# A change to a kernel

A Trainium2 kernel in Tile. Each change is traced through the code before it is run; then its result is given, and at the end why.

## The inputs

From the reference program:

~~~python
D_MODEL = 2048
BATCH = 1
SEQ = 512
DEPTH = 1
HEAD_DIM = 128
A_Q_HEADS = 8
A_KV_HEADS = 2
A_GROUP = A_Q_HEADS // A_KV_HEADS
WINDOW = 128
A_BLOCK = 128
B_HEADS = 8
GRID_W = 64
WIN_H = 8
WIN_W = 16
Q_COL_BLOCK = 16
K_COL_SPAN = Q_COL_BLOCK + WIN_W
D_FF = 5632
CONV_W = 3
ROPE_THETA = 10000.0
EPS = 1e-6
NEG = -1e30
A_Q_DIM = A_Q_HEADS * HEAD_DIM
A_KV_DIM = A_KV_HEADS * HEAD_DIM
B_DIM = B_HEADS * HEAD_DIM
IN_SPLITS = [A_Q_DIM, A_KV_DIM, A_KV_DIM, B_DIM, B_DIM, B_DIM, D_MODEL, D_MODEL]
IN_COLS = sum(IN_SPLITS)
kernel_name = "hybrid_window_gqa_natten_convglu"
_drawn_inputs = setup_inputs
def setup_inputs(seed: int = 0) -> dict:
    key = jax.random.key(seed)
    ks = jax.random.split(key, 20)
    f32 = jnp.float32
    def nrm(k, shape, scale):
        return jax.random.normal(k, shape, f32) * scale
    L = DEPTH
    return {
        "x": jax.random.normal(ks[0], (BATCH, SEQ, D_MODEL), f32),
        "norm_mix": 1.0 + nrm(ks[1], (L, D_MODEL), 0.02),
        "w_in": nrm(ks[2], (L, D_MODEL, IN_COLS), D_MODEL ** -0.5),
        "a_q_norm": 1.0 + nrm(ks[3], (L, HEAD_DIM), 0.02),
        "a_k_norm": 1.0 + nrm(ks[4], (L, HEAD_DIM), 0.02),
        "a_sink": nrm(ks[5], (L, A_Q_HEADS), 0.5),
        "b_q_norm": 1.0 + nrm(ks[6], (L, HEAD_DIM), 0.02),
        "b_k_norm": 1.0 + nrm(ks[7], (L, HEAD_DIM), 0.02),
        "b_rpb": nrm(ks[8], (L, B_HEADS, 2 * WIN_H - 1, 2 * WIN_W - 1), 0.1),
        "w_branch_a": nrm(ks[9], (L, A_Q_DIM, D_MODEL), A_Q_DIM ** -0.5),
        "w_branch_b": nrm(ks[10], (L, B_DIM, D_MODEL), B_DIM ** -0.5),
        "w_out": nrm(ks[11], (L, D_MODEL, D_MODEL), D_MODEL ** -0.5),
        "norm_ffn": 1.0 + nrm(ks[12], (L, D_MODEL), 0.02),
        "w_up": nrm(ks[13], (L, D_MODEL, 2 * D_FF), D_MODEL ** -0.5),
        "conv_w": nrm(ks[14], (L, CONV_W, 2 * D_FF), CONV_W ** -0.5),
        "conv_b": nrm(ks[15], (L, 2 * D_FF), 0.01),
        "w_down": nrm(ks[16], (L, D_FF, D_MODEL), D_FF ** -0.5),
    }
def setup_inputs(seed=0):
    import zlib
    import numpy as np
    out = dict(_drawn_inputs(seed))
    spreads = {}
    factors = {'norm_mix': 8.0,
     'a_q_norm': 8.0,
     'a_k_norm': 8.0,
     'a_sink': 8.0,
     'b_q_norm': 8.0,
     'b_k_norm': 8.0,
     'b_rpb': 6.726,
     'norm_ffn': 3.904,
     'conv_b': 7.769}
    for name, (base, spread) in spreads.items():
        noise = np.random.default_rng([zlib.crc32(name.encode()), seed]).standard_normal(out[name].shape)
        drawn = base * np.exp(spread * noise) if base else spread * noise
        out[name] = __import__('jax').numpy.asarray(drawn.astype(out[name].dtype))
    for name, factor in factors.items():
        out[name] = (out[name] * factor).astype(out[name].dtype)
    return out
~~~

## The kernel

This version passes the check below. Parts that the changes do not touch are left out, as marked.

~~~python
import math
from collections import deque
from contextlib import ExitStack
from functools import partial
import concourse.bass as bass
import concourse.tile as tile
from concourse import mybir
from concourse.masks import make_identity
from concourse._compat import with_exitstack
F32 = mybir.dt.float32
F32R = mybir.dt.float32r
AF = mybir.ActivationFunctionType
ALU = mybir.AluOpType
AX = mybir.AxisListType
PSUM = bass.MemoryType.PSUM
P = 128
D = 2048
S = 512
NT = S // P
KD = D // P
D_FF = 5632
HD = 128
EPS = 1e-6
ISQ = 1.0 / math.sqrt(HD)
KEPT = (("gffn", 16), ("conv_w", 264), ("conv_b", 88))
SMALLS = (("gqb", 1), ("gkb", 1), ("sink", 8), ("gqa", 128), ("gka", 128),
          ("cos", 256), ("sin", 256), ("mask_a", 384), ("mask_b", 112))
N_SLOTS, N_P, N_TR, AHEAD = 56, 8, 4, 400
ATTENTION_RATE, RATE = 1.25, 3
UP_EARLY = (0, 1)
READY = (2, 4, 6, 9, 12, 15, 16, 16)
C_QA, C_KVA, C_QB, C_KB, C_VB, C_GA, C_GB = 0, 1024, 1536, 2560, 3584, 4608, 6656
@with_exitstack
def trunk_kernel(
    ctx: ExitStack,
    tc: tile.TileContext,
    x_t, w_in, w_branch_a, w_branch_b, w_out, w_up, w_down,
    norm_mix, small_in, bias_b,
    out,
):
    nc = tc.nc
    pool = lambda name, bufs, **kw: ctx.enter_context(tc.tile_pool(name=name, bufs=bufs, **kw))
    const = pool("const", 1)
    big = pool("big", 1)
    tmp = pool("tmp", 1)
    small = pool("small", 4)
    pool("edge", 1, side="right").tile([P, 8], F32, tag="edge", name="edge")
    wst_ctx, att_ctx = ExitStack(), ExitStack()
    wst = wst_ctx.enter_context(
        tc.tile_pool(name="wst", bufs=3, side="right", reuse_waits="tile"))
    attp = lambda name, bufs, **kw: att_ctx.enter_context(tc.tile_pool(name=name, bufs=bufs, **kw))
    att = attp("att", 1)
    banks = {
        "mm": attp("pmm", 4, space=PSUM),
        "tr": attp("ptr", N_TR, space=PSUM),
    }
    def slot(dt=F32):
        return big.tile([P, S], dt, tag="s", name="s", bufs=N_SLOTS)
    def scratch():
        return tmp.tile([P, S], F32, tag="t", name="t", bufs=4)
    def bank(tag):
        return banks[tag].tile([P, S], F32, tag=tag, name=tag)
    def dma(dst, src):
        tc.keep_in_program_order(nc.sync.dma_start(dst, src))
    def mm(o, l, r, start, stop):
        nc.tensor.matmul(o, l, r, start=start, stop=stop, skip_group_check=True)
    gmix = const.tile([P, KD], F32, tag="gmix", name="gmix")
    dma(gmix, norm_mix)
    warm = const.tile([P, 1], F32, tag="warm", name="warm")
    nc.vector.memset(warm, 0.0)
    nc.scalar.activation(warm, warm, AF.Square)
    ident = const.tile([P, P], F32, tag="ident", name="ident")
    make_identity(nc, ident)
    mhalf = const.tile([P, 16], F32, tag="mhalf", name="mhalf")
    nc.gpsimd.memset(mhalf, -0.5)
    ones = const.tile([P, P], F32, tag="ones", name="ones")
    nc.gpsimd.memset(ones, 1.0)
    nsink = const.tile([P, 8], F32, tag="nsink", name="nsink")
    n_kept = sum(width for _, width in KEPT)
    smalls = const.tile([P, n_kept], F32, tag="smalls", name="smalls")
    masks = att.tile([P, small_in.shape[1] - n_kept], F32, tag="masks", name="masks")
    part = {}
    for held, names in ((smalls, KEPT), (masks, SMALLS)):
        at = 0
        for name, width in names:
            part[name] = held[:, at:at + width]
            at += width
    gffn, gqb, gkb, mb = part["gffn"], part["gqb"], part["gkb"], part["mask_b"]
    gqa, gka, sink_s, ma, cb = part["gqa"], part["gka"], part["sink"], part["mask_a"], part["conv_b"]
    cw = part["conv_w"].rearrange("p (f w) -> p f w", w=3)
    cos_s = part["cos"].rearrange("p (t f) -> p t f", t=NT)
    sin_s = part["sin"].rearrange("p (t f) -> p t f", t=NT)
    def load_smalls():
        dma(smalls, small_in[:, :n_kept])
        dma(masks, small_in[:, n_kept:])
        nc.vector.tensor_scalar(nsink, sink_s, -1.0, None, op0=ALU.mult)
    steps, units, queue = [], [], deque()
    at = {"load": 0, "sums": 0, "prep": 0, "use": 0, "early": 0}
    def step(layout, w, cols, acts, evac, k0=0, nk=KD, before=None, pre=None, post=None, rate=RATE):
        width = sum(n for _, n in cols)
        kpb = 1024 // width
        steps.append(partial(
            run_step, layout, kpb, width, nk, acts, evac, before, pre, post, rate))
        for k in range(0, nk, kpb):
            units.append(Plain(w, k0 + k, kpb, cols))
    class Plain:
        def __init__(self, w, k, kpb, cols):
            self.w, self.k, self.kpb, self.cols = w, k, kpb, cols
        def load(self, pieces=1):
            kpb = self.kpb
            self.raw = wst.tile([P, 1024], F32, tag="raw", name="raw", bufs=3)
            view, c0 = self.raw.rearrange("p (a n) -> p a n", a=kpb), 0
            for c, n in self.cols:
                for a in range(0, kpb, kpb // pieces):
                    b = a + kpb // pieces
                    dma(
                        view[:, a:b, c0:c0 + n],
                        self.w[(self.k + a) * P:(self.k + b) * P, c:c + n].rearrange(
                            "(a p) n -> p a n", p=P))
                c0 += n
        def prep(self, pieces=1):
            self.load(pieces)
            hi = wst.tile([P, 1024], F32R, tag="hi", name="hi", bufs=2)
            lo = wst.tile([P, 1024], F32R, tag="lo", name="lo", bufs=2)
            n = 1024 // pieces
            for c in range(0, 1024, n):
                nc.scalar.copy(hi[:, c:c + n], self.raw[:, c:c + n])
                nc.vector.tensor_tensor(
                    lo[:, c:c + n], self.raw[:, c:c + n], hi[:, c:c + n].bitcast(F32),
                    ALU.subtract)
            self.hi = hi.rearrange("p (a n) -> p a n", a=self.kpb)
            self.lo = lo.rearrange("p (a n) -> p a n", a=self.kpb)
    def prep_to(n, **kw):
        for u in units[at["prep"]:n + 1]:
            if isinstance(u, Product) and "w" not in ffn:
                return
            u.prep(**kw)
            at["prep"] += 1
    def advance():
        prep_to(at["use"] + 1)
        while at["sums"] < len(twins) and twins[at["sums"]].first <= at["use"] + 2:
            if "f" not in ffn:
                return
            twins[at["sums"]].sums()
            at["sums"] += 1
        while at["load"] < len(twins) and twins[at["load"]].first <= at["use"] + 4:
            if at["early"] < len(early):
                break
            twins[at["load"]].load()
            at["load"] += 1
        make_early()
    def next_unit():
        u = units[at["use"]]
        at["use"] += 1
        return u
    def run_queued(n):
        with tc.high_priority(offset=AHEAD):
            for _ in range(min(n, len(queue))):
                queue.popleft()()
    def run_step(layout, kpb, width, nk, acts, evac, before, pre, post, rate):
        if pre:
            pre()
        outs = width // P if layout == "f" else NT
        ps = [bank("mm") for _ in range(outs)]
        for kb in range(nk // kpb):
            if before:
                before(kb)
            u = next_unit()
            hi, lo = u.hi, u.lo
            advance()
            run_queued(int((kb + 1) * rate) - int(kb * rate))
            for o in range(outs):
                for a in range(kpb):
# ... lines 174 to 181 left out
                    mm(dst, lh, rh, k == 0, False)
                    mm(dst, lh, rl, False, False)
                    mm(dst, ll, rh, False, k == nk - 1)
        for o in range(outs):
            evac(o, ps[o])
        if post:
            post()
    last = {}
    def split(src, alloc=slot, g=None):
        hi, lo = alloc(F32R), alloc(F32R)
        if g is None:
            nc.scalar.copy(hi, src)
            nc.vector.tensor_tensor(lo, src, hi.bitcast(F32), ALU.subtract)
        else:
            last["act"] = nc.scalar.activation(hi, src, AF.Copy, scale=g).ins
            last["dve"] = nc.vector.scalar_tensor_tensor(
                lo, src, g, hi.bitcast(F32), op0=ALU.mult, op1=ALU.subtract).ins
        return hi, lo
    def rs_from(ss, n, count):
        nc.vector.tensor_scalar(ss, ss, 1.0 / count, EPS, op0=ALU.mult, op1=ALU.add)
        nc.gpsimd.tensor_tensor(ss, ss, mhalf[:, :n], ALU.pow)
    def square_sum(name, k, src):
        if k == 0:
            sq = sums[name] = tmp.tile([P, S], F32, tag="sq", name="sq", bufs=1)
            nc.scalar.activation(sq, src, AF.Square)
        else:
            one = scratch()
            nc.scalar.activation(one, src, AF.Square)
            nc.vector.tensor_tensor(sums[name], sums[name], one, ALU.add)
    def row_factor(name):
        sq, b = sums[name], bank("tr" if "tr" in banks else "mm")
        for t in range(NT):
            nc.tensor.matmul(b[:, t:t + 1], sq[:, t * P:(t + 1) * P], ones[:, :1],
                             start=True, stop=True)
        rs = const.tile([P, NT], F32, tag="rs" + name, name="rs")
        nc.vector.tensor_scalar(rs, b[:, :NT], 1.0 / D, EPS, op0=ALU.mult, op1=ALU.add)
        nc.gpsimd.tensor_tensor(rs, rs, mhalf[:, :NT], ALU.pow)
        for t in range(NT):
            dg = scratch()[:, :P]
            nc.vector.tensor_scalar(dg, ident, rs[:, t:t + 1], None, op0=ALU.mult)
            nc.tensor.matmul(b[:, t * P:(t + 1) * P], ones, dg, start=True, stop=True)
        row = const.tile([P, S], F32, tag="row", name="row")
        nc.scalar.copy(row, b)
        return rs, row
    hT, h2T, rows, sums = [], [], {}, {}
    xt, squared = [], []
    def load_xT(n):
        for k in range(len(xt), len(xt) + n):
            xt.append(slot())
            dma(xt[k], x_t[k * P:(k + 1) * P])
    def first_loads():
        load_xT(1)
        hT.append(split(xt[0], g=gmix[:, :1]))
        prep_to(0, pieces=2)
        load_xT(1)
        prep_to(1)
        load_xT(4)
    def split_hT(kb):
        done = len(hT)
        for k in range(done, READY[kb]):
            hT.append(split(xt[k], g=gmix[:, k:k + 1]))
        load_xT(min(READY[min(kb + 3, 7)] , KD) - len(xt))
        if kb == 5:
            load_smalls()
        with tc.issue_after(last["act"]), tc.issue_after(last["dve"]):
            for k in range(len(squared), done):
                squared.append(square_sum("m", k, xt[k]))
        if kb == 7:
            rows["rs"], rows["m"] = row_factor("m")
    def head_square(ps, nh, t, sums):
        raw = att.tile([P, 4, HD], F32, tag="qr", name="qr", bufs=5)
        nc.scalar.activation(raw[:, :nh], ps[:, :nh * HD].rearrange("p (h d) -> p h d", d=HD),
                             AF.Copy, scale=rows["rs"][:, t:t + 1])
        sq = scratch().rearrange("p (h d) -> p h d", d=HD)
        nc.scalar.activation(sq[:, :nh], raw[:, :nh], AF.Square)
        rs = sums[:, t, :nh]
        nc.vector.tensor_reduce(rs, sq[:, :nh], AX.X, ALU.add)
        rs_from(rs, nh, HD)
        return raw
    def head_norm(raw, nh, t, sums):
        nc.vector.tensor_tensor(
            raw[:, :nh], raw[:, :nh],
            sums[:, t, :nh].unsqueeze(2).to_broadcast([P, nh, HD]), ALU.mult)
    def rotary(raw, nh, g, t):
        nc.vector.tensor_tensor(
            raw[:, :nh], raw[:, :nh], g.unsqueeze(1).to_broadcast([P, nh, HD]), ALU.mult)
        r4 = raw.rearrange("p h (two f) -> p h two f", two=2)[:, :nh]
        a = scratch().rearrange("p (h two f) -> p h two f", two=2, f=HD // 2)[:, :nh]
        b = scratch().rearrange("p (h two f) -> p h two f", two=2, f=HD // 2)[:, :nh]
        cs = cos_s[:, t].unsqueeze(1).unsqueeze(1).to_broadcast([P, nh, 2, HD // 2])
        sn = sin_s[:, t].unsqueeze(1).unsqueeze(1).to_broadcast([P, nh, 2, HD // 2])
        nc.vector.tensor_tensor(a, r4, cs, ALU.mult)
        nc.vector.tensor_tensor(b, r4, sn, ALU.mult)
        nc.vector.tensor_tensor(r4[:, :, 0], a[:, :, 0], b[:, :, 1], ALU.subtract)
        nc.vector.tensor_tensor(r4[:, :, 1], a[:, :, 1], b[:, :, 0], ALU.add)
    def heads_T(tiles, h, g=None, grid=False):
        b = bank("tr")
        bv = b.rearrange("p (j r c) -> p r j c", j=4, r=8)
        for t in range(NT):
            o = bv[:, 2 * t:2 * t + 2] if grid else b[:, t * P:(t + 1) * P]
            nc.tensor.transpose(o, tiles[t][:, h], ident)
        return split(b, g=g)
    def row_heads(cols, nh, rotate, finish, on_evac=None, then=(), **kw):
        tiles, sums, res = [None] * NT, small.tile([P, NT, 4], F32, tag="rq", name="rq", bufs=3), [None] * nh
        def evac(t, ps):
            if on_evac:
                on_evac(t, ps)
            tiles[t] = head_square(ps, nh, t, sums)
        def rows_of(t):
            head_norm(tiles[t], nh, t, sums)
            if rotate is not None:
                rotary(tiles[t], nh, rotate, t)
        def head(h):
            res[h] = finish(tiles, h)
        def post():
            queue.extend(partial(rows_of, t) for t in range(NT))
            queue.extend(partial(head, h) for h in range(nh))
            queue.extend(then)
        step("t", w_in, cols, hT, evac, post=post, rate=ATTENTION_RATE, **kw)
        return res
    def split_rows(vh, vl, ps, rs):
        nc.scalar.activation(vh, ps, AF.Copy, scale=rs)
        nc.vector.scalar_tensor_tensor(
            vl, ps, rs, vh.bitcast(F32), op0=ALU.mult, op1=ALU.subtract)
    def v_b(pair):
        raws, res = [], [None] * 2
        def evac(m, ps):
            v = att.tile([P, S], F32, tag="v", name="v", bufs=4)
            nc.scalar.copy(
                v.rearrange("p (j r c) -> p j r c", j=4, r=8),
                ps.rearrange("p (r j c) -> p j r c", j=4, r=8))
            raws.append(v)
        def head(h):
            v = raws[h].rearrange("p (j r c) -> p j r c", j=4, r=8)
            nc.vector.tensor_tensor(
                v, v, rows["m"].rearrange("p (r j c) -> p j r c", j=4, r=8), ALU.mult)
            b = bank("tr")
            for j in range(4):
                nc.tensor.transpose(
                    b[:, j * P:(j + 1) * P], raws[h][:, j * P:(j + 1) * P], ident)
            res[h] = split(b)
        step("f", w_in, [(C_VB + pair * 256, 256)], hT, evac,
             post=lambda: queue.extend(partial(head, h) for h in range(2)),
             rate=ATTENTION_RATE)
        return res
    def kq_b(pair, v):
        def finish(tiles, h):
            return heads_T(tiles, h, gqb if h < 2 else gkb, grid=True)
        def run(i):
            behind(attention_b(pair * 2 + i, res[i], res[2 + i], v[i]))
        res = row_heads(
            [(C_QB + pair * 256, 256), (C_KB + pair * 256, 256)], 4, None, finish,
            then=[partial(run, 0), partial(run, 1)] + [behind] * (pair == 3))
    def kv_a(**kw):
        vh, vl = [], []
        def evac_v(t, ps):
            if t % 2 == 0:
                vh.append(slot(F32R))
                vl.append(slot(F32R))
            half = slice((t % 2) * 256, (t % 2) * 256 + 256)
            split_rows(vh[-1][:, half], vl[-1][:, half], ps[:, 256:], rows["rs"][:, t:t + 1])
        k = row_heads([(C_KVA, 512)], 2, gka, heads_T, on_evac=evac_v, **kw)
        return k, (vh, vl)
    def q_a(half, k, v):
        def run(i):
            behind(attention_a(half * 4 + i, res[i], k, v))
        res = row_heads([(C_QA + half * 512, 512)], 4, gqa, heads_T,
                        then=[partial(run, i) for i in range(4)])
    pending = []
    def behind(finish=None):
        if pending:
            pending.pop()()
        if finish:
            pending.append(finish)
    def attention(dst, q, k, v_at, add_bias, sink_h=None, grid=False):
        nm = small.tile([P, 4], F32, tag="nm", name="nm")
        sm = small.tile([P, 4], F32, tag="sm", name="sm")
        pr, spans = [], []
        for j in range(4):
# ... lines 361 to 368 left out
            s = att.tile([P, 384], F32, tag="p", name="p", bufs=N_P)
# ... lines 370 to 379 left out
        if sink_h is not None:
            es = small.tile([P, 4], F32, tag="es", name="es")
            nc.scalar.activation(es, nm, AF.Exp, bias=sink_s[:, sink_h:sink_h + 1])
            nc.vector.tensor_tensor(sm, sm, es, ALU.add)
        rc = small.tile([P, 4], F32, tag="rc", name="rc")
# ... lines 385 to 389 left out
    def attention_out(dst, pr, spans, v_at, grid):
        acc = bank("tr")
        for kt in range(4):
# ... lines 393 to 399 left out
            ph = att.tile([P, 384], F32R, tag="ph", name="ph", bufs=2)
            pl = att.tile([P, 384], F32R, tag="pl", name="pl", bufs=2)
# ... lines 402 to 408 left out
        res = att.tile([P, S], F32, tag="o", name="o", bufs=2)
# ... lines 410 to 416 left out
    def attention_b(h, q, k, v):
        bias = att.tile([P, 384], F32, tag="bias", name="bias", bufs=2)
        dma(bias, bias_b[:, h * 384:(h + 1) * 384])
        def add_bias(j, k0, n, ps, s):
            off = (k0 - j + 1) * P
            m0, nt = ((0, 2), (32, 3), (32, 3), (80, 2))[j]
            nc.vector.scalar_tensor_tensor(
                s, ps, ISQ, bias[:, off:off + n], op0=ALU.mult, op1=ALU.add)
            s4 = s.rearrange("p (i r c) -> p i r c", i=nt, c=16)
            msk = mb[:, m0:m0 + nt * 16].rearrange("p (i c) -> p i c", c=16)
            nc.vector.tensor_tensor(
                s4, s4, msk.unsqueeze(2).to_broadcast([P, nt, 8, 16]), ALU.add)
        return attention(
            out_b[h], q, k,
            lambda kt: (v[0][:, kt * P:(kt + 1) * P], v[1][:, kt * P:(kt + 1) * P]),
            add_bias, grid=True)
    def attention_a(h, q, k, v):
        g = h // 4
        def add_bias(j, k0, n, ps, s):
            off = (k0 - j + 1) * P
            nc.vector.scalar_tensor_tensor(
                s, ps, ISQ, ma[:, off:off + n], op0=ALU.mult, op1=ALU.add)
        def v_at(kt):
            c = (kt % 2) * 256 + g * P
            return v[0][kt // 2][:, c:c + P], v[1][kt // 2][:, c:c + P]
        return attention(out_a[h], q, k[g], v_at, add_bias, sink_h=h)
    dram = pool("dram", 1, space=bass.MemoryType.DRAM)
    out_a = [dram.tile([P, S], F32, name=f"out_a{h}") for h in range(8)]
    out_b = [dram.tile([P, S], F32, name=f"out_b{h}") for h in range(8)]
    ka, va = kv_a(before=split_hT, pre=first_loads)
    q_a(0, ka, va)
    v = v_b(0)
    q_a(1, ka, va)
    for pair in range(4):
        kq_b(pair, v)
        if pair < 3:
            v = v_b(pair + 1)
    ffn, twins, early, made = {}, [], [], deque()
    class Twin:
        def __init__(self, w, d, c, first, kept):
            self.w, self.first = w[d][:, :, :, :, c:c + 256], first
            self.kept = kept and dram.tile([P, 4, 512], F32, name=f"sums{first}")
        def fetch(self, *planes):
            self.f = ffn["f"].tile([P, 7, 512], F32, tag="f", name="f", bufs=2)
            for f, a, h in ((0, 0, 0), (1, 1, 0), (3, 0, 1), (6, 1, 1)):
                if f in planes:
                    dma(self.f[:, f].rearrange("p (b n) -> p b n", b=2), self.w[:, :, a, h])
        def load(self):
            if self.kept:
                self.fetch(0, 1, 6)
                dma(self.f[:, 2:6], self.kept)
            else:
                self.fetch(0, 1, 3, 6)
        def add(self):
            f = self.f
            nc.vector.tensor_tensor(
                f[:, 2:4], f[:, 0:7:6], f[:, 3].unsqueeze(1).to_broadcast([P, 2, 512]), ALU.add)
            nc.vector.tensor_tensor(f[:, 4], f[:, 2], f[:, 6], ALU.add)
            nc.vector.tensor_tensor(f[:, 5], f[:, 4], f[:, 1], ALU.add)
        def sums(self):
            if not self.kept:
                self.add()
        def fetch_all(self):
            self.fetch(0, 1, 3, 6)
        def keep(self):
            nc.gpsimd.dma_start(self.kept, self.f[:, 2:6])
    def make_early():
        at["tick"] = at.get("tick", 0) + 1
        if "f" not in ffn or at["early"] == len(early) and not made:
            return
        if made and made[0][1] == 1:
            made.popleft()[0].keep()
        elif made and made[0][1] == 0 and (len(made) == 2 or at["early"] == len(early)):
            made[0][0].add()
            made[0][1] = 1
            return
        while len(made) < 2 and at["early"] < len(early):
            t = early[at["early"]]
            t.fetch_all()
            made.append([t, 0])
            at["early"] += 1
    class Product:
        def __init__(self, twin, i):
            self.twin, self.s = twin, slice(i * 256, i * 256 + 256)
        def prep(self):
            self.parts = []
            for tag, a, b in (("a", 0, 4), ("b", 4, 7)):
                hi = ffn["w"].tile([P, b - a, 256], F32R, tag="h" + tag, name="wh", bufs=2)
                lo = ffn["w"].tile([P, b - a, 256], F32R, tag="l" + tag, name="wl", bufs=2)
                f = self.twin.f[:, a:b, self.s]
                nc.scalar.copy(hi, f)
                nc.vector.tensor_tensor(lo, f, hi.bitcast(F32), ALU.subtract)
                self.parts += [(hi[:, i], lo[:, i]) for i in range(b - a)]
    def quad(tag):
        return ffn["q"].tile([P, 2, S], F32, tag=tag, name=tag, bufs=2)
    def forms(src):
        y = src.rearrange("p j (t n) -> p (j t) n", t=2)
        t = quad("o").rearrange("p j (t n) -> p (j t) n", t=2)
        nc.vector.tensor_tensor(t[:, 0], y[:, 3], y[:, 1], ALU.subtract)
        nc.vector.tensor_tensor(t[:, 1], y[:, 0], y[:, 1], ALU.subtract)
        nc.vector.tensor_tensor(t[:, 2], t[:, 0], y[:, 0], ALU.add)
        nc.vector.tensor_tensor(t[:, 3], t[:, 2], y[:, 2], ALU.subtract)
        res = []
        for v in (y[:, 0], y[:, 2], t[:, 0], t[:, 1], t[:, 2], y[:, 3], t[:, 3]):
            o = slot(F32R)
            nc.scalar.copy(o[:, :256], v)
            nc.vector.tensor_tensor(o[:, 256:], v, o[:, :256].bitcast(F32), ALU.subtract)
            res.append(o)
        return res
    def products(w, c, pairs, acts, evac, before=None, kept=False):
        def run():
            ps = []
            for i, j in enumerate(pairs):
                if before:
                    before(i)
                u = next_unit()
                for f, (wh, wl) in enumerate(u.parts):
                    if i == 0:
                        ps.append(bank("mm"))
                    a = acts[j][f]
                    for m in range(2):
                        o, s = ps[f][:, m * 256:(m + 1) * 256], slice(m * P, (m + 1) * P)
                        mm(o, wh[:, s], a[:, :256], i == m == 0, False)
                        mm(o, wh[:, s], a[:, 256:], False, False)
                        mm(o, wl[:, s], a[:, :256], False, i == len(pairs) - 1 and m == 1)
                if i == len(pairs) - 1:
                    combine(ps, evac)
                advance()
                run_queued(1)
            if before:
                before(len(pairs))
        steps.append(run)
        v = w.rearrange("(d b a p) (h n) -> d p b a h n", b=2, a=2, p=P, h=2)
        for j in pairs[::2]:
            t = Twin(v, j // 2, c, len(units), kept)
            twins.append(t)
            units.extend(Product(t, i) for i in range(2))
            if kept:
                early.append(t)
    def combine(ps, evac):
        q1, q2, q7, q5, q6, q3, q4 = [p.rearrange("p (m n) -> p m n", m=2) for p in ps]
        v = lambda: scratch().rearrange("p (m n) -> p m n", m=2)
        top, low, p1, u3 = quad("u"), quad("u"), v(), v()
        left, right = slice(0, 256), slice(256, 512)
        nc.scalar.copy(p1, q1)
        nc.vector.tensor_tensor(top[:, :, left], q2, p1, ALU.add)
        nc.vector.tensor_tensor(p1, p1, q6, ALU.subtract)
        nc.vector.scalar_tensor_tensor(u3, q7, -1.0, p1, op0=ALU.mult, op1=ALU.subtract)
        nc.vector.tensor_tensor(low[:, :, right], u3, q5, ALU.subtract)
        nc.vector.tensor_tensor(p1, p1, q5, ALU.add)
        nc.vector.tensor_tensor(top[:, :, right], q3, p1, ALU.add)
        nc.vector.tensor_tensor(low[:, :, left], u3, q4, ALU.subtract)
        evac(top, low)
    def end_attention():
        run_queued(len(queue))
        behind()
        att_ctx.close()
        ffn["f"], ffn["q"] = pool("f", 2), pool("q", 2)
        banks.clear()
        banks["mm"] = pool("pmm2", 8, space=PSUM)
    ra, sg, merged, oa, ob = {}, {}, [None] * KD, [], []
    def gates(c0, base, evac, **kw):
        step("f", w_in, [(c0 + base * P, 512)], hT, lambda m, ps: evac(base + m, ps), **kw)
    def branch(w, m0, acts, evac, **kw):
        step("f", w, [(m0 * P, 512)], acts, lambda m, ps: evac(m0 + m, ps), nk=8, **kw)
    def sigmoid(m, ps, s):
        nc.vector.tensor_tensor(s, ps, rows["m"], ALU.mult)
        nc.scalar.activation(s, s, AF.Sigmoid)
    half = {}
    def slot_of(tag):
        if tag is None:
            return slot()
        if tag not in half:
            half[tag] = quad(tag)
            return half[tag][:, 0]
        return half.pop(tag)[:, 1]
    def gate_first(store):
        def evac(m, ps):
            tag = {2: "u", 3: "o"}.get(m // 4) if store is sg else None
            store[m] = slot_of(tag)
            sigmoid(m, ps, store[m])
        return evac
    def gate_after(m, ps):
        s = scratch()
        sigmoid(m, ps, s)
        nc.vector.tensor_tensor(ra[m], ra[m], s, ALU.mult)
    def evac_a(m, ps):
        if m < 8:
            nc.vector.tensor_tensor(ra[m], ps, ra[m], ALU.mult)
        else:
            ra[m] = slot_of("a" if m < 12 else None)
            nc.scalar.copy(ra[m], ps)
    def evac_b(m, ps):
        s, r = sg[m], ra[m]
        nc.vector.tensor_tensor(s, ps, s, ALU.mult)
        nc.vector.tensor_tensor(r, r, s, ALU.add)
        merged[m] = split(r)
    def split_out(dst, src):
        for o in src:
            t = scratch()
            dma(t, o)
            dst.append(split(t))
    for blk in range(2):
        gates(C_GA, blk * 4, gate_first(ra))
    def before_a():
        end_attention()
        split_out(oa, out_a)
# ... lines 624 to 627 left out
    def before_b(kb):
        if kb >= 4:
            split_out(ob, out_b[2 * kb - 8:2 * kb - 6])
# ... lines 631 to 634 left out
    x2, h2, scaled = [None] * KD, {}, {}
    total = [[dram.tile([P, 2, S], F32, name=f"total{h}{s}") for s in range(4)] for h in range(2)]
    def scale_pair(j):
        scaled[j] = quad("a")
        for i in range(2):
            m = 2 * j + i
            nc.scalar.activation(scaled[j][:, i], x2[m], AF.Copy, scale=gffn[:, m:m + 1])
    def form_pair(j):
        if j not in scaled:
            scale_pair(j)
        h2[j] = forms(scaled.pop(j))
    def project_out(n):
        def pre():
            for m in range(4 * n, 4 * n + 4):
                x2[m] = slot()
                dma(x2[m], x_t[m * P:(m + 1) * P])
        def before(kb):
            if n == 1 and kb in (2, 5):
                form_pair(0 if kb == 2 else 1)
            if n == 2 and kb == 3:
                scale_pair(2)
                scale_pair(3)
            if n == 3 and kb in (2, 4, 6, 7):
                form_pair({2: 2, 4: 3, 6: 4, 7: 5}[kb])
        def evac(o, ps):
            m = 4 * n + o
            nc.vector.tensor_tensor(x2[m], ps, x2[m], ALU.add)
            nc.gpsimd.dma_start(total[m // 8][m % 8 // 2][:, m % 2], x2[m])
            square_sum("f", m, x2[m])
        def post():
            if n == 3:
                wst_ctx.close()
                ffn["w"] = ctx.enter_context(
                    tc.tile_pool(name="w", bufs=2, side="right", reuse_waits="tile"))
                prep_to(at["use"] + 1)
                form_pair(6)
                form_pair(7)
        step("f", w_out, [(n * 512, 512)], merged, evac, pre=pre, before=before, post=post)
    for n in range(4):
        project_out(n)
    pairs_ff = D_FF // 256
    act = [dram.tile([P, 2, S], F32, name=f"act{j}") for j in range(pairs_ff)]
    def conv(u, idx):
        o, before, after = quad("o"), quad("a"), quad("a")
        nc.vector.tensor_tensor(
            u, u, rows["f"].unsqueeze(1).to_broadcast([P, 2, S]), ALU.mult)
        for m in range(2):
            i = idx + m
            nc.scalar.activation(
                o[:, m], u[:, m], AF.Identity, bias=cb[:, i:i + 1], scale=cw[:, i, 1:2])
            nc.scalar.activation(before[:, m], u[:, m], AF.Copy, scale=cw[:, i, 0:1])
            nc.scalar.activation(after[:, m], u[:, m], AF.Copy, scale=cw[:, i, 2:3])
        nc.gpsimd.dma_start(o[:, :, 1:], before[:, :, :S - 1], accum_op=ALU.add)
        nc.gpsimd.dma_start(o[:, :, :S - 1], after[:, :, 1:], accum_op=ALU.add)
        return o
    def up(s):
        def evac(gate, val):
            held = {}
            def gate_part():
                held["g"] = conv(gate, 2 * s)
            def val_part():
                held["v"] = conv(val, 44 + 2 * s)
            def out_part():
                g, v = held["g"], held["v"]
                nc.scalar.activation(g, g, AF.Silu)
                nc.vector.tensor_tensor(v, g, v, ALU.mult)
                nc.gpsimd.dma_start(act[s], v)
            queue.extend((gate_part, lambda: None, lambda: None, val_part,
                          lambda: None, lambda: None, out_part))
        def before(i):
            if s == 0 and i == 5:
                rows["f"] = row_factor("f")[1]
            if s == pairs_ff - 1 and i >= 1:
                form_down(0, i - 1)
        products(w_up, s * 256, range(8), h2, evac, before=before, kept=s in UP_EARLY)
    def down(part, pairs, nxt=()):
        last = not nxt
        skip = len(pairs) - len(nxt)
        for s in range(4):
            old = []
            def evac(top, low, s=s, old=old):
                for h, t in enumerate((top, low)):
                    if not last:
                        nc.gpsimd.dma_start(total[h][s], t, accum_op=ALU.add)
                    else:
                        nc.vector.tensor_tensor(t, t, old[h], ALU.add)
                        m = 8 * h + 2 * s
                        nc.scalar.dma_start(
                            out[m * P:(m + 2) * P].rearrange("(m p) n -> p m n", p=P), t)
            def before(i, s=s, old=old):
                if last and i == len(pairs) - 2:
                    for h in range(2):
                        old.append(quad("a"))
                        dma(old[h], total[h][s])
                if s == 3:
                    for n in FORM[part][i]:
                        form_down(part + 1, n)
            products(w_down, s * 256, pairs, down_forms[part], evac, before=before, kept=True)
    down_forms = {0: {}, 1: {}, 2: {}}
    def form_down(part, j):
        a = quad("a")
        dma(a, act[j])
        down_forms[part][j] = forms(a)
    FORM = {0: [()] + [(8 + i,) for i in range(8)],
            1: [()] + [(16 + i,) for i in range(6)] + [(), ()],
            2: [()] * 9}
    for s in range(pairs_ff):
        up(s)
    down(0, range(0, 8), range(8, 16))
# ... lines 744 to 747 left out
def kernel(**inputs):
# ... lines 749 to 762 left out
    def col_mask(j, t0, t1):
        qc = 16 * j + np.arange(P)[:, None] % 16
        kc = 16 * t0 + np.arange(16 * (t1 - t0))[None, :]
        cs = np.clip(qc - 8, 0, 48)
        return np.where((kc >= cs) & (kc < cs + 16), 0.0, -1e30)
# ... lines 768 to 795 left out
    args = [nc.dram_tensor(n, v.shape, mybir.dt.from_np(v.dtype), kind="ExternalInput").ap()
            for n, v in arrays.items()]
    args.append(nc.dram_tensor("out_x", (D, S), F32, kind="ExternalOutput").ap())
# ... lines 799 to 803 left out
~~~

## The check

Each version is built for the chip and then run in the instruction-level simulator with its race detector on. The run must end, and the outputs must be finite and agree with the reference within bounds. A version can fail by a data race, a semaphore race, a deadlock, NaN or inf, wrong values, a read of memory that it has not written, or a refusal by the build. The simulator fills memory that was never written with NaN and refuses most reads of bytes that still belong to an earlier tile. Tile gives a tile its slot at its first write; tiles of one tag take their slots in the order in which the code first writes them, while other ready work may be reordered; a deadlock over slots is found when the kernel is built.

## Change 1, to the kernel above

~~~diff
--- before.py
+++ after.py
@@ -27,7 +27,6 @@
           ("cos", 256), ("sin", 256), ("mask_a", 384), ("mask_b", 112))
 N_SLOTS, N_P, N_TR, AHEAD = 56, 8, 4, 400
 ATTENTION_RATE, RATE = 1.25, 3
-UP_EARLY = (0, 1)
 READY = (2, 4, 6, 9, 12, 15, 16, 16)
 C_QA, C_KVA, C_QB, C_KB, C_VB, C_GA, C_GB = 0, 1024, 1536, 2560, 3584, 4608, 6656
 @with_exitstack
@@ -42,14 +41,13 @@
     pool = lambda name, bufs, **kw: ctx.enter_context(tc.tile_pool(name=name, bufs=bufs, **kw))
     const = pool("const", 1)
     big = pool("big", 1)
-    tmp = pool("tmp", 1)
     small = pool("small", 4)
     pool("edge", 1, side="right").tile([P, 8], F32, tag="edge", name="edge")
-    wst_ctx, att_ctx = ExitStack(), ExitStack()
-    wst = wst_ctx.enter_context(
-        tc.tile_pool(name="wst", bufs=3, side="right", reuse_waits="tile"))
+    wst_ctx, att_ctx, f_ctx = ExitStack(), ExitStack(), ExitStack()
+    wst = wst_ctx.enter_context(tc.tile_pool(name="wst", bufs=3, reuse_waits="tile"))
     attp = lambda name, bufs, **kw: att_ctx.enter_context(tc.tile_pool(name=name, bufs=bufs, **kw))
-    att = attp("att", 1)
+    att = attp("att", 1, side="right")
+    tmp = {"p": attp("tmp", 1, side="right"), "n": 4}
     banks = {
         "mm": attp("pmm", 4, space=PSUM),
         "tr": attp("ptr", N_TR, space=PSUM),
@@ -57,7 +55,7 @@
     def slot(dt=F32):
         return big.tile([P, S], dt, tag="s", name="s", bufs=N_SLOTS)
     def scratch():
-        return tmp.tile([P, S], F32, tag="t", name="t", bufs=4)
+        return tmp["p"].tile([P, S], F32, tag="t", name="t", bufs=tmp["n"])
     def bank(tag):
         return banks[tag].tile([P, S], F32, tag=tag, name=tag)
     def dma(dst, src):
@@ -95,7 +93,7 @@
         dma(masks, small_in[:, n_kept:])
         nc.vector.tensor_scalar(nsink, sink_s, -1.0, None, op0=ALU.mult)
     steps, units, queue = [], [], deque()
-    at = {"load": 0, "sums": 0, "prep": 0, "use": 0, "early": 0}
+    at = {"load": 0, "sums": 0, "prep": 0, "use": 0}
     def step(layout, w, cols, acts, evac, k0=0, nk=KD, before=None, pre=None, post=None, rate=RATE):
         width = sum(n for _, n in cols)
         kpb = 1024 // width
@@ -138,16 +136,10 @@
             at["prep"] += 1
     def advance():
         prep_to(at["use"] + 1)
-        while at["sums"] < len(twins) and twins[at["sums"]].first <= at["use"] + 2:
-            if "f" not in ffn:
-                return
-            twins[at["sums"]].sums()
-            at["sums"] += 1
-        while at["load"] < len(twins) and twins[at["load"]].first <= at["use"] + 4:
-            if at["early"] < len(early):
-                break
-            twins[at["load"]].load()
-            at["load"] += 1
+        for phase, d in (("sums", 2), ("load", 4 if "single" in ffn else 6)):
+            while at[phase] < len(batches) and batches[at[phase]].ready(phase, at["use"] + d):
+                getattr(batches[at[phase]], phase)()
+                at[phase] += 1
         make_early()
     def next_unit():
         u = units[at["use"]]
@@ -202,7 +194,7 @@
         nc.gpsimd.tensor_tensor(ss, ss, mhalf[:, :n], ALU.pow)
     def square_sum(name, k, src):
         if k == 0:
-            sq = sums[name] = tmp.tile([P, S], F32, tag="sq", name="sq", bufs=1)
+            sq = sums[name] = tmp["p"].tile([P, S], F32, tag="sq", name="sq", bufs=1)
             nc.scalar.activation(sq, src, AF.Square)
         else:
             one = scratch()
@@ -451,79 +443,92 @@
         kq_b(pair, v)
         if pair < 3:
             v = v_b(pair + 1)
-    ffn, twins, early, made = {}, [], [], deque()
+    ffn, batches, early, made = {}, [], [], []
+    keep = tc.keep_in_program_order
     class Twin:
         def __init__(self, w, d, c, first, kept):
             self.w, self.first = w[d][:, :, :, :, c:c + 256], first
             self.kept = kept and dram.tile([P, 4, 512], F32, name=f"sums{first}")
-        def fetch(self, *planes):
-            self.f = ffn["f"].tile([P, 7, 512], F32, tag="f", name="f", bufs=2)
-            for f, a, h in ((0, 0, 0), (1, 1, 0), (3, 0, 1), (6, 1, 1)):
-                if f in planes:
-                    dma(self.f[:, f].rearrange("p (b n) -> p b n", b=2), self.w[:, :, a, h])
+        def ready(self, phase, n):
+            return "f" in ffn and not early and self.first <= n
         def load(self):
-            if self.kept:
-                self.fetch(0, 1, 6)
-                dma(self.f[:, 2:6], self.kept)
+            self.x = ffn["f"].tile([P, 4, 512], F32, tag="x", name="x", bufs=3)
+            for f, (a, h) in enumerate(((0, 0), (1, 0), (1, 1), (0, 1))):
+                dma(self.x[:, f].rearrange("p (b n) -> p b n", b=2), self.w[:, :, a, h])
+        def sums(self):
+            self.s = ffn["f"].tile([P, 3, 512], F32, tag="s", name="sm", bufs=1)
+            x, s = self.x, self.s
+            keep(nc.vector.tensor_tensor(s[:, 1], x[:, 0], x[:, 3], ALU.add))
+            keep(nc.vector.tensor_tensor(x[:, 3], x[:, 3], x[:, 2], ALU.add))
+            keep(nc.vector.tensor_tensor(s[:, 0], s[:, 1], x[:, 2], ALU.add))
+            keep(nc.vector.tensor_tensor(s[:, 2], s[:, 0], x[:, 1], ALU.add))
+        def store(self):
+            nc.gpsimd.dma_start(self.kept[:, 0], self.x[:, 3])
+            nc.gpsimd.dma_start(self.kept[:, 1:], self.s)
+        def part(self, b, i):
+            return (self.s if b else self.x)[:, :, i * 256:i * 256 + 256]
+    class Single:
+        def __init__(self, twin, i):
+            self.twin, self.i, self.first = twin, i, twin.first + i
+        def ready(self, phase, n):
+            return "single" in ffn and self.first <= n
+        def load(self):
+            f = self.f = ffn["f"].tile([P, 7, 256], F32, tag="f", name="f", bufs=4)
+            w = self.twin.w[:, self.i]
+            dma(f[:, 0:2], w[:, :, 0])
+            dma(f[:, 2], w[:, 1, 1])
+            if self.twin.kept is False:
+                dma(f[:, 3], w[:, 0, 1])
             else:
-                self.fetch(0, 1, 3, 6)
-        def add(self):
-            f = self.f
-            nc.vector.tensor_tensor(
-                f[:, 2:4], f[:, 0:7:6], f[:, 3].unsqueeze(1).to_broadcast([P, 2, 512]), ALU.add)
-            nc.vector.tensor_tensor(f[:, 4], f[:, 2], f[:, 6], ALU.add)
-            nc.vector.tensor_tensor(f[:, 5], f[:, 4], f[:, 1], ALU.add)
+                dma(f[:, 3:], self.twin.kept[:, :, self.i * 256:self.i * 256 + 256])
         def sums(self):
-            if not self.kept:
-                self.add()
-        def fetch_all(self):
-            self.fetch(0, 1, 3, 6)
-        def keep(self):
-            nc.gpsimd.dma_start(self.kept, self.f[:, 2:6])
+            if self.twin.kept is False:
+                f = self.f
+                keep(nc.vector.tensor_tensor(f[:, 5], f[:, 0], f[:, 3], ALU.add))
+                keep(nc.vector.tensor_tensor(f[:, 3], f[:, 3], f[:, 2], ALU.add))
+                keep(nc.vector.tensor_tensor(f[:, 4], f[:, 5], f[:, 2], ALU.add))
+                keep(nc.vector.tensor_tensor(f[:, 6], f[:, 4], f[:, 1], ALU.add))
+        def part(self, b, i):
+            return self.f[:, 4:] if b else self.f[:, :4]
     def make_early():
-        at["tick"] = at.get("tick", 0) + 1
-        if "f" not in ffn or at["early"] == len(early) and not made:
+        if "f" not in ffn or not early:
             return
-        if made and made[0][1] == 1:
-            made.popleft()[0].keep()
-        elif made and made[0][1] == 0 and (len(made) == 2 or at["early"] == len(early)):
-            made[0][0].add()
-            made[0][1] = 1
-            return
-        while len(made) < 2 and at["early"] < len(early):
-            t = early[at["early"]]
-            t.fetch_all()
-            made.append([t, 0])
-            at["early"] += 1
+        move = ("load", "sums", "store")[len(made)]
+        getattr(early[0], move)()
+        made.append(move)
+        if move == "store":
+            made.clear()
+            early.pop(0)
     class Product:
-        def __init__(self, twin, i):
-            self.twin, self.s = twin, slice(i * 256, i * 256 + 256)
+        def __init__(self, batch, i):
+            self.batch, self.i = batch, i
         def prep(self):
             self.parts = []
-            for tag, a, b in (("a", 0, 4), ("b", 4, 7)):
-                hi = ffn["w"].tile([P, b - a, 256], F32R, tag="h" + tag, name="wh", bufs=2)
-                lo = ffn["w"].tile([P, b - a, 256], F32R, tag="l" + tag, name="wl", bufs=2)
-                f = self.twin.f[:, a:b, self.s]
-                nc.scalar.copy(hi, f)
-                nc.vector.tensor_tensor(lo, f, hi.bitcast(F32), ALU.subtract)
-                self.parts += [(hi[:, i], lo[:, i]) for i in range(b - a)]
+            for b, (tag, n) in enumerate((("a", 4), ("b", 3))):
+                hi = ffn["w"].tile([P, n, 256], F32R, tag="h" + tag, name="wh", bufs=2)
+                lo = ffn["w"].tile([P, n, 256], F32R, tag="l" + tag, name="wl", bufs=2)
+                f = self.batch.part(b, self.i)
+                keep(nc.scalar.copy(hi, f))
+                keep(nc.vector.tensor_tensor(lo, f, hi.bitcast(F32), ALU.subtract))
+                self.parts += [(hi[:, i], lo[:, i]) for i in range(n)]
     def quad(tag):
         return ffn["q"].tile([P, 2, S], F32, tag=tag, name=tag, bufs=2)
     def forms(src):
         y = src.rearrange("p j (t n) -> p (j t) n", t=2)
-        t = quad("o").rearrange("p j (t n) -> p (j t) n", t=2)
-        nc.vector.tensor_tensor(t[:, 0], y[:, 3], y[:, 1], ALU.subtract)
-        nc.vector.tensor_tensor(t[:, 1], y[:, 0], y[:, 1], ALU.subtract)
-        nc.vector.tensor_tensor(t[:, 2], t[:, 0], y[:, 0], ALU.add)
-        nc.vector.tensor_tensor(t[:, 3], t[:, 2], y[:, 2], ALU.subtract)
+        one, two = (scratch().rearrange("p (t n) -> p t n", t=2) for _ in range(2))
+        t = one[:, 0], one[:, 1], two[:, 0], two[:, 1]
+        nc.vector.tensor_tensor(
+            one, y[:, 3::-3], y[:, 1].unsqueeze(1).to_broadcast([P, 2, 256]), ALU.subtract)
+        nc.vector.tensor_tensor(t[2], t[0], y[:, 0], ALU.add)
+        nc.vector.tensor_tensor(t[3], t[2], y[:, 2], ALU.subtract)
         res = []
-        for v in (y[:, 0], y[:, 2], t[:, 0], t[:, 1], t[:, 2], y[:, 3], t[:, 3]):
+        for v in (y[:, 0], y[:, 2], t[3], t[1], t[2], t[0], y[:, 3]):
             o = slot(F32R)
             nc.scalar.copy(o[:, :256], v)
             nc.vector.tensor_tensor(o[:, 256:], v, o[:, :256].bitcast(F32), ALU.subtract)
             res.append(o)
         return res
-    def products(w, c, pairs, acts, evac, before=None, kept=False):
+    def products(w, c, pairs, acts, evac, before=None, single=False, kept=()):
         def run():
             ps = []
             for i, j in enumerate(pairs):
@@ -548,30 +553,33 @@
         steps.append(run)
         v = w.rearrange("(d b a p) (h n) -> d p b a h n", b=2, a=2, p=P, h=2)
         for j in pairs[::2]:
-            t = Twin(v, j // 2, c, len(units), kept)
-            twins.append(t)
-            units.extend(Product(t, i) for i in range(2))
-            if kept:
+            t = Twin(v, j // 2, c, len(units), j // 2 in kept)
+            held = [Single(t, 0), Single(t, 1)] if single else [t, t]
+            batches.extend(held if single else held[:1])
+            units.extend(Product(b, i) for i, b in enumerate(held))
+            if j // 2 in kept:
                 early.append(t)
     def combine(ps, evac):
-        q1, q2, q7, q5, q6, q3, q4 = [p.rearrange("p (m n) -> p m n", m=2) for p in ps]
+        q1, q2, q4, q5, q6, q7, q3 = [p.rearrange("p (m n) -> p m n", m=2) for p in ps]
         v = lambda: scratch().rearrange("p (m n) -> p m n", m=2)
-        top, low, p1, u3 = quad("u"), quad("u"), v(), v()
+        top, low, p1, v2 = quad("u"), quad("u"), v(), v()
         left, right = slice(0, 256), slice(256, 512)
-        nc.scalar.copy(p1, q1)
-        nc.vector.tensor_tensor(top[:, :, left], q2, p1, ALU.add)
-        nc.vector.tensor_tensor(p1, p1, q6, ALU.subtract)
-        nc.vector.scalar_tensor_tensor(u3, q7, -1.0, p1, op0=ALU.mult, op1=ALU.subtract)
-        nc.vector.tensor_tensor(low[:, :, right], u3, q5, ALU.subtract)
-        nc.vector.tensor_tensor(p1, p1, q5, ALU.add)
-        nc.vector.tensor_tensor(top[:, :, right], q3, p1, ALU.add)
-        nc.vector.tensor_tensor(low[:, :, left], u3, q4, ALU.subtract)
+        keep(nc.scalar.copy(p1, q1))
+        keep(nc.vector.tensor_tensor(top[:, :, left], q2, p1, ALU.add))
+        keep(nc.vector.tensor_tensor(v2, p1, q6, ALU.subtract))
+        keep(nc.vector.tensor_tensor(p1, v2, q5, ALU.add))
+        keep(nc.vector.scalar_tensor_tensor(v2, q7, -1.0, v2, op0=ALU.mult, op1=ALU.subtract))
+        keep(nc.vector.tensor_tensor(low[:, :, right], v2, q5, ALU.subtract))
+        keep(nc.vector.tensor_tensor(low[:, :, left], v2, q4, ALU.subtract))
+        keep(nc.vector.tensor_tensor(top[:, :, right], q3, p1, ALU.add))
         evac(top, low)
     def end_attention():
         run_queued(len(queue))
         behind()
         att_ctx.close()
-        ffn["f"], ffn["q"] = pool("f", 2), pool("q", 2)
+        ffn["q"] = pool("q", 2, side="right")
+        tmp["p"], tmp["n"] = pool("tmp2", 1, side="right"), 3
+        ffn["f"] = f_ctx.enter_context(tc.tile_pool(name="f", bufs=3, side="right"))
         banks.clear()
         banks["mm"] = pool("pmm2", 8, space=PSUM)
     ra, sg, merged, oa, ob = {}, {}, [None] * KD, [], []
@@ -664,8 +672,7 @@
         def post():
             if n == 3:
                 wst_ctx.close()
-                ffn["w"] = ctx.enter_context(
-                    tc.tile_pool(name="w", bufs=2, side="right", reuse_waits="tile"))
+                ffn["w"] = ctx.enter_context(tc.tile_pool(name="w", bufs=2, reuse_waits="tile"))
                 prep_to(at["use"] + 1)
                 form_pair(6)
                 form_pair(7)
@@ -674,39 +681,45 @@
         project_out(n)
     pairs_ff = D_FF // 256
     act = [dram.tile([P, 2, S], F32, name=f"act{j}") for j in range(pairs_ff)]
+    def scale(u):
+        keep(nc.vector.tensor_tensor(
+            u, u, rows["f"].unsqueeze(1).to_broadcast([P, 2, S]), ALU.mult))
     def conv(u, idx):
         o, before, after = quad("o"), quad("a"), quad("a")
-        nc.vector.tensor_tensor(
-            u, u, rows["f"].unsqueeze(1).to_broadcast([P, 2, S]), ALU.mult)
         for m in range(2):
             i = idx + m
-            nc.scalar.activation(
-                o[:, m], u[:, m], AF.Identity, bias=cb[:, i:i + 1], scale=cw[:, i, 1:2])
-            nc.scalar.activation(before[:, m], u[:, m], AF.Copy, scale=cw[:, i, 0:1])
-            nc.scalar.activation(after[:, m], u[:, m], AF.Copy, scale=cw[:, i, 2:3])
+            keep(nc.scalar.activation(
+                o[:, m], u[:, m], AF.Identity, bias=cb[:, i:i + 1], scale=cw[:, i, 1:2]))
+            keep(nc.scalar.activation(before[:, m], u[:, m], AF.Copy, scale=cw[:, i, 0:1]))
+            keep(nc.scalar.activation(after[:, m], u[:, m], AF.Copy, scale=cw[:, i, 2:3]))
         nc.gpsimd.dma_start(o[:, :, 1:], before[:, :, :S - 1], accum_op=ALU.add)
         nc.gpsimd.dma_start(o[:, :, :S - 1], after[:, :, 1:], accum_op=ALU.add)
         return o
     def up(s):
         def evac(gate, val):
             held = {}
-            def gate_part():
-                held["g"] = conv(gate, 2 * s)
-            def val_part():
-                held["v"] = conv(val, 44 + 2 * s)
             def out_part():
                 g, v = held["g"], held["v"]
-                nc.scalar.activation(g, g, AF.Silu)
-                nc.vector.tensor_tensor(v, g, v, ALU.mult)
+                keep(nc.scalar.activation(g, g, AF.Silu))
+                keep(nc.vector.tensor_tensor(v, g, v, ALU.mult))
                 nc.gpsimd.dma_start(act[s], v)
-            queue.extend((gate_part, lambda: None, lambda: None, val_part,
-                          lambda: None, lambda: None, out_part))
+            wait = lambda: None
+            queue.extend((
+                partial(scale, gate), lambda: held.update(g=conv(gate, 2 * s)),
+                wait, partial(scale, val), lambda: held.update(v=conv(val, 44 + 2 * s)),
+                wait, wait, out_part))
         def before(i):
             if s == 0 and i == 5:
                 rows["f"] = row_factor("f")[1]
             if s == pairs_ff - 1 and i >= 1:
                 form_down(0, i - 1)
-        products(w_up, s * 256, range(8), h2, evac, before=before, kept=s in UP_EARLY)
+            if s == pairs_ff - 1 and i == 6:
+                f_ctx.close()
+                ffn["f"] = ctx.enter_context(
+                    tc.tile_pool(name="f2", bufs=4, side="right", reuse_waits="tile"))
+                ffn["single"] = True
+                advance()
+        products(w_up, s * 256, range(8), h2, evac, before=before)
     def down(part, pairs, nxt=()):
         last = not nxt
         skip = len(pairs) - len(nxt)
@@ -729,7 +742,8 @@
                 if s == 3:
                     for n in FORM[part][i]:
                         form_down(part + 1, n)
-            products(w_down, s * 256, pairs, down_forms[part], evac, before=before, kept=True)
+            products(w_down, s * 256, pairs, down_forms[part], evac, before=before,
+                     single=True, kept=[d for d in range(11) if d % 3 != 2])
     down_forms = {0: {}, 1: {}, 2: {}}
     def form_down(part, j):
         a = quad("a")
~~~

### Trace

1. Diff in order.
 - `UP_EARLY` goes, so up twins have no stored sums.
 - `tmp` moves into the attention context on the right side, later replaced by `tmp2` with 3 `t` buffers. `wst` moves left.
 - `at` loses "early". `advance` walks `batches` by `ready`, sums at distance 2 and loads at 6 (4 once "single").
 - `square_sum` uses `tmp["p"]`.
 - `Twin`: the 7-plane `f` tile (bufs=2) becomes `x` of 4 planes (bufs=3) and `s` of 3 planes (bufs=1). Its vector sums are wrapped in `keep`.
 - `Single`: 7×256 `f` tiles, bufs=4. `make_early` does one move per call.
 - `Product.prep`, `combine`, `scale`, `conv` and `out_part` wrap compute in `keep`.
 - `forms` uses two scratches, a `3::-3` slice and a new order of results.
 - `products` makes singles for down, with stored sums for d%3 != 2.
 - `end_attention` opens q, tmp2, f. Pool w moves left. `f_ctx` closes in the last up step at i=6.

2. Space after `end_attention`, in bytes per partition. big 56×2048 = 114688. wst 12288+8192+8192 = 28672. f 3×8192+6144 = 30720. q 6×4096 = 24576. tmp2 3×2048+2048 = 8192. Sum 206848. const is about 4800, small about 704 from the printed tags, edge 32: 212384 in all. The limit is about 212,800, so it fits by about 400 on the printed lines. Later w is 28672, exactly wst's size, and f2 is 4×7168 = 28672, below f. Right-side opening order q, tmp2, f allows `f_ctx.close()` first. No overflow shows.

3. Does the plane permutation keep the algebra? Now x0=A11, x1=A12, x2=A22, x3=A21+A22, s0=A11+A21+A22, s1=A11+A21, s2=s0+A12. `s[:, 1]` reads x3 before x3 is overwritten. Results are y0, y2, t3, t1, t2, t0, y3. Formerly A22 met t3, A21+A22 met t1, the triple sum t2, A11+A21 t0, the full sum y3; all match. `combine` unpacks `q1, q2, q4, q5, q6, q7, q3`, with q4 = A22's product, q7 = A11+A21's and q3 = the full sum's. v2 = p1−q6, p1 = v2+q5, v2 = −q7−v2 reproduce the old formulas, and each vector instruction has one PSUM input. `Single.load` fills f0, f1, f2, and f3..f6 from `kept`, whose plane 0 is x3 and 1..3 are s. Agreement throughout.

4. `y[:, 3::-3]` names planes 3 and 0, giving t0 = y3−y1 and t1 = y0−y1, the old values. Whether the slicing helper takes a negative step is not printed; the Trainium skill does not say that a negative free-dimension step is refused, and it mentions step −1 as legal for VectorE. Left as a small risk.

5. Do the early moves finish in time? Kept d in 0..10 with d%3≠2: 0,1,3,4,6,7,9,10 = 8, times four s = 32 twins, 96 moves. Units after attention ends, partly in left-out step lists: branch a 16, two GA gates 16, four GB gates 32, branch b 16, out 32: 112 apparently. So `early` empties about 16 advances before the up units. The exact number rests on lines 624–634, left out. If it did not empty, prep would meet a twin without `x`, a build error.

6. The boundary into the up products. Let U be the first up unit, so twin n has `first` U+2n.
 - use=U−6: load twin 0. U−4: twin 1. U−2: sums of twin 0, load twin 2.
 - Last trip of the last out step, kb=7: `next_unit()` makes use=U, then `advance()`. `prep_to(U+1)` meets `if isinstance(u, Product) and "w" not in ffn: return`. `ffn["w"]` is made only in `post`, after the loop, so twin 0 is not prepared.
 - The same advance goes on: sums distance 2, twin 1 has first U+2 ≤ U+2, so `twin1.sums()` is written into the program. Load distance 6: twin 3, U+6 ≤ U+6, is also loaded.
 - Only then `post` runs `prep_to(at["use"] + 1)`, preparing U and U+1, which are twin 0's halves.

7. Is this order harmless? `x` has 3 slots and twin 3 is the fourth: its DMA waits for twin 0's readers. That wait alone could be met, as the readers are on other engines and need no later DMA. The old loads also ran one ahead of bufs there. The `s` tile is stricter: bufs=1. Twin 1's first write, `keep(nc.vector.tensor_tensor(s[:, 1], x[:, 0], x[:, 3], ALU.add))`, needs twin 0's `s` released, and release waits for all its accessors. Those include, for both halves, `keep(nc.vector.tensor_tensor(lo, f, hi.bitcast(F32), ALU.subtract))` with `f = self.batch.part(1, i)`, that is `self.s`.

8. Could the scheduler move those reads ahead? Without `keep` it could, as other ready work may be reordered. But both are VectorE instructions wrapped in `tc.keep_in_program_order`, and twin 1's sums precede twin 0's `lo` in the program. So sums(1) waits for the slot, the slot waits for lo(0), and lo(0) is held behind sums(1). Even part a's `lo`, which reads x, is held behind it. That is a cycle on the single slot. If the helper made one chain over all engines, the cycle would remain, as the load of twin 3 would join it.

9. Was the old code exposed? It had the sums in the twin's own `f` tile and no `keep` on vector work, so twin 0's reads could go first. The new bufs=1 and the new `keep` together form the fault. In steady state the order is right: at use=F, `prep_to(F+1)` precedes sums of F+2. Only the missing "w" at the boundary inverts it.

10. Remaining places. Switch to singles at last-up i=6: use=U0+6, all up units through U0+7 are prepared. Sums of single 0 (first U0+8) comes before its load, but it is kept, so sums does nothing; load covers U0+8..U0+10 before prep at the next advance. Non-kept d=2 is loaded at distance 4 and summed at 2. Four f buffers cover loads through use+4 after use+1 is prepared: use+2..use+4, three live. No fault there. `rows["f"]` is made at s=0, i=5, before any `scale` is queued.

11. Weighing: the cycle of steps 6–8 depends on no timing, provided `early` is empty by then, which the count supports. It is met when the build schedules slots. A refusal over the slice or the close space is less likely. Forecast: a deadlock over the single `s` slot, found at the build.

Verdict before the run: it deadlocks (chance of passing: 13 in 100).

### Result

The version passed the check. It also gave the right result on a Trainium2 chip.

## Why change 1 passed

A near version deadlocked:

~~~text
DeadlockException: Deadlock detected!
Tile mm_20640 (needed by I-20641, InstMatmult from kernel.py::64) is waiting for a slot of tag 'mm' (without tag= or offset=, a tile's tag is its name) of pool 'pmm2' (bufs=8); all of that tag's slots are held by mm_19921, mm_19928, mm_19935, mm_19942, mm_19949, mm_19956, mm_19963, mm_20633.
Tile f_20503 (needed by I-20504, InstDMACopy from kernel.py::62) is waiting for a slot of tag 'f' (without tag= or offset=, a tile's tag is its name) of pool 'f2' (bufs=4); all of that tag's slots are held by f_20437, f_20441, f_20445, f_20449.
If the tiles on a line above must be live at the same time, raise bufs= for their tag or give some of them another tag.
[cut]
~~~

From that version to this one:

~~~diff
--- before.py
+++ after.py
@@ -137,5 +137,5 @@
     def advance():
         prep_to(at["use"] + 1)
-        for phase, d in (("sums", 2), ("load", 6)):
+        for phase, d in (("sums", 2), ("load", 4 if "single" in ffn else 6)):
             while at[phase] < len(batches) and batches[at[phase]].ready(phase, at["use"] + d):
                 getattr(batches[at[phase]], phase)()
~~~

Most fragile is the change to singles. Pool `f2` gives tag `f` `bufs=4`, and `dma` keeps loads in program order. Let U0 be the first unit of the last up step. `advance()` in `before(6)` runs at use U0+6, when all units through U0+7 are prepared. With `4 if "single" in ffn else 6` it loads U0+8 to U0+10: three tiles. Afterwards each advance prepares through use+1 first, so use+2 to use+4 are unread: three of four slots.

The near version's `("load", 6)` gives U0+8 to U0+12: five tiles. The fifth needs a slot that `Product.prep` of U0+8 frees, and that is written at the next advance. The same advance then writes a sixth load, U0+13, which needs `prep` of U0+9, written one advance later. The message shows the sixth waiting: `f_20503` waits while `f_20437`, `f_20441`, `f_20445`, `f_20449` hold `f2`. The numbers fit code order: a single takes four (its tile and three DMAs), and from 20453 to 20503 there is room for exactly the 42 matmuls of U0+6 and the eight tiles and instructions of U0+8's `prep`. So the four holders are U0+9 to U0+12, and U0+8's slot was already freed. The next transfer through `dma` is that of `form_down(0, 6)`, `dma(a, act[j])`, written after the stuck load. The other half is the full `pmm2`: seven banks from `mm_19921` to `mm_19963` are spaced by one tile and six matmuls, as the banks of one `products` output not yet combined. `prep` of U0+9 is written after that `combine`, and the scratch tiles of `combine` come after those of `form_down(0, 6)` in tag `t`, so tag order and kept order likely closed the cycle; the cut message does not name the link. The rule, from code and message: a load written ahead of its slot's reader is safe only if that reader does not depend on something behind the load, and keeping such loads within `bufs` makes sure of it. One load too many need not hang by itself, as the fifth load here and the fourth `x` of step 7 show.

The trace in hindsight. Step 8 went wrong: "So sums(1) waits for the slot, the slot waits for lo(0), and lo(0) is held behind sums(1)." The emission order in step 6 is right, and so is `bufs=1` for `sm`. What was assumed is that `tc.keep_in_program_order` holds lo(0) behind a slot-blocked sums(1). No printed line defines the helper that way, and step 8 itself left its scope open; step 11 still called the cycle independent of timing. Step 9's conclusion that "The new bufs=1 and the new `keep` together form the fault" falls with it. The pass shows that no cycle forms there; how the helper or scheduler avoids it is not shown.

The near version agrees: its diff leaves this boundary alone, and the printed part of its message is about `pmm2` and about `f2`, which is opened only in the last up step. That part does not report the `sm` tile.

Step 10 had the deciding count, three live `f` tiles for four slots, and closed it correctly, but briefly. The passing version lacks the fault of steps 6 to 8. The space total of step 2 and the algebra of step 3 recount correctly.

To carry over. When a prefetch distance or its batch size changes, count the tiles loaded but not yet read at the switch and in steady state against `bufs`. Do not call a cycle certain when one edge rests on an ordering helper whose definition is not printed.
